# A change to a kernel

A Trainium2 kernel in raw Bass. Each change is traced through the code before it is run; then its result is given, and at the end why.

## The inputs

From the reference program:

~~~python
D_MODEL = 1024
BATCH = 1
SEQ = 512
DEPTH = 2
HEAD_DIM = 64
GRID_W = 64
BLOCK = 128
NA_HEADS = 8
NA_ROW_K = 8
NA_COL_K = 16
SW_Q_HEADS = 8
SW_KV_HEADS = 2
SW_WINDOW = 128
DIFF_HEADS = 4
N_BRANCH = 3
BRANCH_W = 512
D_FF = 2816
ROPE_THETA = 10000.0
EPS = 1e-6
NEG = -1e30
A_W = NA_HEADS * HEAD_DIM
B_QW = SW_Q_HEADS * HEAD_DIM
B_KVW = SW_KV_HEADS * HEAD_DIM
C_QKW = 2 * DIFF_HEADS * HEAD_DIM
C_VW = DIFF_HEADS * 2 * HEAD_DIM
SPLIT_SIZES = (A_W, A_W, A_W, B_QW, B_KVW, B_KVW, C_QKW, C_QKW, C_VW, N_BRANCH * D_MODEL)
IN_COLS = sum(SPLIT_SIZES)
DEPTH_2 = 1
N_META = 16
NEG_INF = -1e30
SWA_WINDOW = 128
SWA_Q_HEADS = 8
SWA_KV_HEADS = 2
SWA_GROUP = SWA_Q_HEADS // SWA_KV_HEADS
FOX_HEADS = 8
LRU_WIDTH = D_MODEL // 2
LRU_BLOCKS = 8
LRU_BLOCK_DIM = LRU_WIDTH // LRU_BLOCKS
CONV_WIDTH = 4
LRU_C = 8.0
REL_BUCKETS = 32
REL_MAX_DIST = 128
D_FF_2 = ((-(-8 * D_MODEL // 3)) + 255) // 256 * 256
IN_COLS_2 = sum(SPLIT_SIZES_2)
_drawn_inputs = setup_inputs
def setup_inputs(seed=0):
    out = dict(first_inputs(seed))
    for name, value in second_inputs(seed + 1).items():
        if name != "x":
            out[name + "_2"] = value
    return out
def setup_inputs(seed=0):
    import zlib
    import numpy as np
    out = dict(_drawn_inputs(seed))
    spreads = {}
    factors = {'sw_sink': 8.0,
     'rel_bias_table_2': 3.363,
     'norm_mix_2': 4.657,
     'swa_sinks_2': 200.0,
     'conv_b_2': 3.486,
     'lru_b_r_2': 32.579,
     'lru_b_i_2': 8.0,
     'norm_ffn_2': 7.299}
    for name, (base, spread) in spreads.items():
        noise = np.random.default_rng([zlib.crc32(name.encode()), seed]).standard_normal(out[name].shape)
        drawn = base * np.exp(spread * noise) if base else spread * noise
        out[name] = __import__('jax').numpy.asarray(drawn.astype(out[name].dtype))
    for name, factor in factors.items():
        out[name] = (out[name] * factor).astype(out[name].dtype)
    return out
~~~

## The kernel

This version passes the check below. Parts that the changes do not touch are left out, as marked.

~~~python
import math
from contextlib import ExitStack
import numpy as np
import concourse.bass as bass
from concourse import mybir
F32 = mybir.dt.float32
F32R = mybir.dt.float32r
ALU = mybir.AluOpType
ACT = mybir.ActivationFunctionType
AX = mybir.AxisListType
MUL, ADD, SUB, MAX, MIN = ALU.mult, ALU.add, ALU.subtract, ALU.max, ALU.min
P = 128
# ... lines 13 to 34 left out
def consts():
# ... lines 36 to 46 left out
    c["mask_b"] = np.where(np.abs(q + P - k) <= 128, 0.0, NEG).astype(f)
    k1 = np.arange(P)[None, :]
    c["mask_t"] = np.where(k1 <= q, 0.0, NEG).astype(f)
# ... lines 50 to 57 left out
def pack(x):
# ... lines 59 to 64 left out
    out["dn"] = np.stack([tiles_t(a) for a in (x["ffn1_w_down"][0], x["ffn2_w_down"][0], x["ffn1_w_down"][1],
                                               x["ffn2_w_down"][1], x["w_ffn_out_2"][0])])
# ... lines 67 to 111 left out
    for t, (q0, k0) in enumerate(((0, 0), (16, 8), (48, 32))):
# ... lines 113 to 116 left out
        np.copyto(out["rpb"][..., 256 * t:256 * t + 256], x["na_rpb"][:, :, dr, np.clip(dc, 0, 30)],
                  where=(kc >= start) & (kc < start + 16))
# ... lines 119 to 126 left out
    bucket = np.where(d < 16, d, np.minimum(16 + (scaled * 16).astype(np.int32), 31))
    dist = d[:, None] + P - np.arange(2 * P)[None, :]
    out["sbias"] = np.full((8, P, 2 * P), NEG, f)
    for i in range(8):
        rows = x["rel_bias_table_2"][bucket[np.clip(dist, 0, P - 1)], i // 2 + 4 * (i % 2)]
        np.copyto(out["sbias"][i], rows, where=(dist >= 0) & (dist < P))
# ... lines 133 to 139 left out
    def up(self, *events):
        self.n += 1
        for event in events:
            self.at[event] = self.n
        return self.handle, 1
# ... lines 145 to 151 left out
    def wait_ge(self, signal, *event):
        if self.counted is None:
            return
        value = self.counted[signal][event]
        if self.passed.get(signal, 0) < value:
            self.passed[signal] = value
            self.e.wait_ge(signal.handle, value)
# ... lines 159 to 304 left out
            mine += [proj("F", "q", 2, 8, [0]), proj("F", "k", 2, 12, [1, 0]), proj("F", "q", 3, 9, [1]), proj("F", "k", 3, 13, [0, 1])]
            mine += [gate(1, m, [m]) for m in range(2)]
            fills[v, "F"] = Fill(mine, [2] * 8 + [3] * 4 + [2] * 6 + [1, 0, 1, 0, 1, 1, 0, 1, 0, 1, 0, 1, 0, 1])
            for m in range(4):
                add(("xc", v, m), win, of(15 + m), 8, ring(6, 2), C2)
            for m in range(2):
                branch(1, m)
            for m in range(4):
                add(("yc", v, m), win, of(19 + m), 8, ring(6), C1)
            for m in range(2, KT):
                gate(1, m, ring(6))
                branch(1, m)
            for m in range(2):
                gate(2, m, ring(6))
            for m in range(KT):
                if m > 1:
                    gate(2, m, ring(6))
                branch(2, m)
        for m in range(KT):
            if v < 6 and m > 4:
                add(("out", v, m), "wout", (l, m), 8, [(2, 0), (1, 5), (3, 4)][m - 5], H2)
            else:
                add(("out", v, m), "wout", (l, m), 8, [(m + 3) % 6 if v < 6 else m % 6], C1)
    return jobs, pieces, cuts, fills
def key_range(i):
    return (0, X0) if i == 0 else (X0 + P * (i - 1), X0 + P * i)
class Units:
    def __init__(self, name, units, lag, per_pair):
        self.name, self.units, self.lag, self.per_pair = name, units, lag, per_pair
        self.n = len(units)
        self.wait = {"B": 5, "C": 3}.get(name, 2)
ATT = {
    "C": Units("C", [(x, j, [1, 2, 3, 4]) for x in range(4) for j in range(1, 5)], 2, 4),
    "B": Units("B", [(x, j, [i for i in (j - 1, j, j + 1) if 1 <= i <= 4]) for x in range(8) for j in range(1, 5)], 3, 8),
    "A": Units("A", [(x, j, [1, 2]) for x in range(8) for j in range(1, 5)], 3, 8),
    "S": Units("S", [(x, j, [j - 1, j]) for x in range(8) for j in range(1, 5)], 3, 8),
    "F": Units("F", [(x, j, list(range(j + 1))) for x in range(8) for j in range(1, 5)], 3, 8),
}
def span_of(st, kts):
    if st == "F":
        return 0, key_range(kts[-1])[1]
    if st == "A":
        return 0, 256
    return key_range(kts[0])[0], key_range(kts[-1])[1]
def head_of(x):
    return x // 2 + 4 * (x % 2)
def build(nc, T, OUT, CUM, VAL):
    JOBS, PIECES, CUTS, FILLS = plan()
    ctx = ExitStack()
    with ctx:
        at = [8320]
        where = {}
        def area(name, size):
            where[name] = at[0]
            at[0] += size
        def sb(name, shape, dt, offset):
            return nc.alloc_sbuf_tensor_at(name, list(shape), dt, offset=offset)
        for name, size in (("h", 8 * TW * 4), ("uh", 18688), ("ul", 18688), ("raw", 4 * 4096),
                           ("split", 4 * 8704), ("tmp", 6 * TW * 4), ("acc", TW * 4), ("rb", 2 * TW * 4),
                           ("small", 1024), ("par", 1216), ("ident", 512), ("ones", 512), ("maskt", 512),
                           ("X", 90368)):
            area(name, size)
        h = sb("h", [P, 8, TW], F32, where["h"])
        uh = sb("uh", [P, 8, 512], F32R, where["uh"])
        ul = sb("ul", [P, 8, 512], F32R, where["ul"])
        y_u = sb("y_u", [P, 8, 512], F32, where["uh"])
        uh6 = sb("uh6", [P, 8, 576], F32R, where["uh"] + 192)
        ul6 = sb("ul6", [P, 8, 576], F32R, where["ul"] + 192)
        y_u5 = sb("y_u5", [P, 8, 576], F32, where["uh"] + 192)
# ... lines 374 to 381 stand in the diff
        small = sb("small", [P, 256], F32, where["small"])
        par = sb("par", [P, NPAR + 64], F32, where["par"])
        ident = sb("ident", [P, P], F32, where["ident"])
        ones = sb("ones", [P, P], F32, where["ones"])
        maskt = sb("maskt", [P, P], F32, where["maskt"])
        X = where["X"]
        assert (X - where["split"]) % 256 == 0
        gx = sb("gx", [P, 6, 2, 512], F32R, X)
        b12 = sb("b12", [P, 1024], F32, X + 16384)
        b21 = sb("b21", [P, 1024], F32, X + 20480)
        XB = X + 24576 + 192
        bh = sb("bh", [P, 7, 1024], F32R, XB)
        bl = sb("bl", [P, 7, 1024], F32R, XB + 28672)
        bf = sb("bf", [P, 7, 1024], F32, XB + 28672)
        ws = sb("ws", [P, 2048], F32, XB + 57344)
        gu = sb("gu", [P, 4, 2, 512], F32R, where["ul"])
        gb = [sb("gb0", [P, 2, 512], F32R, XB - 192), sb("gb1", [P, 2, 512], F32R, XB + 28672 + 64)]
        stk = sb("stk", [P, 12, TW], F32R, X)
        mh = sb("mh", [P, 8, 512], F32R, X)
        ml = sb("ml", [P, 8, 512], F32R, X + 8 * 2048)
        lru = sb("lru", [P, 20, 532], F32, X)
        XV = X + 12 * TW * 4
        V = sb("V", [P, 5, 512], F32, XV)
        PT = sb("PT", [P, 5, 512], F32, XV + 10240)
        XG = XV + 20480
        gates = sb("gates", [P, 2, TW], F32, XG)
        macc = sb("macc", [P, 8, TW], F32, XG + 2 * TW * 4)
        XO = XG + 10 * TW * 4 + 128
        obh = sb("obh", [P, 4, 512], F32R, XO)
        obf = sb("obf", [P, 4, 512], F32, XO)
        obl = sb("obl", [P, 4, 512], F32R, XO + 4 * 2048)
        oblf = sb("oblf", [P, 4, 512], F32, XO + 4 * 2048)
        gate_v = sb("gate_v", [P, TW], F32, XV - 4 * X0)
        gate_p = sb("gate_p", [P, TW], F32, XV + 10240 - 4 * X0)
        stkf = sb("stkf", [P, 12, TW], F32, X)
        XT = XG + 18 * TW * 4
        assert XO + 8 * 2048 <= XT
        tb = sb("tb", [P, 2, 768], F32, XT)
        cos = sb("cos", [P, 512], F32, XT)
        sin = sb("sin", [P, 512], F32, XT + 2048)
        maskb = sb("maskb", [P, 384], F32, XT + 4096)
        sbias = sb("sbias", [P, 2, 256], F32, XT)
        cumb = sb("cumb", [P, 2, TW], F32, XT)
        ci = small[:, 216:256].rearrange("p (j h) -> p j h", h=8)
        cumt = sb("cumt", [8, TW], F32, XT + 4224)
        assert NPAR * 4 + 256 <= 1184 and XT + 6336 <= X + 90368 and XB + 65536 <= X + 90368 and at[0] <= nc.sbuf_usable_end
        PS = ctx.enter_context(nc.psum_tensor("PS", [P, 4096], F32))
        def bank(b, c0=0, c1=512):
# ... lines 430 to 441 stand in the diff
            if c in OPENERS:
                v = [v for v in range(1, 7) if c - OPENERS[c] == first_of(v)][0]
                return (S.mm, "product", v - 1, FT - 1, 7) if ffn_of(v - 1) is not None else (S.dv, "m", v - 1, 7)
            return S.mm, "cut", c - 8 if c - 4 in OPENERS else c - 4
        def u_of(v, part, k, c0, c1):
            if v == 6:
                return (uh6, ul6)[part][:, k, c0:c1]
            return (uh, ul)[part][:, k, c0 - X0:c1 - X0]
        def y_of(v, m, c0=X0, c1=TW):
            return y_u5[:, m, c0:c1] if v == 5 else y_u[:, m, c0 - X0:c1 - X0]
        HB = NPAR
        EPSC, NLAM, SUBG, C8, NC8, EPS4 = NPAR + 48, NPAR + 49, NPAR + 51, NPAR + 53, NPAR + 57, NPAR + 61
        eps, eps4 = par[:, EPSC:EPSC + 1], par[:, EPS4:EPS4 + 1]
        def pcol(name, l, i=0):
            c = PCOLS[name, l] + i
            return par[:, c:c + 1]
        def sm(k, i):
            c = 64 + (k % 8) * 16 + i
            return small[:, c:c + 1]
        GB = [gates[:, 0, :], gates[:, 1, :], gate_v[:, :], gate_p[:, :]] + [stkf[:, i, :] for i in range(8, 12)]
        def gate_buf(v, n, m):
            if (v < 6 and n == 2) or (v == 6 and n == 0):
                return macc[:, m, :]
            if v < 6:
                return GB[m] if n == 1 else [GB[0], GB[1], tmp[:, 2, :], tmp[:, 3, :]][m % 4]
            return gates[:, m % 2, :]
        def pair_slots(p):
            s = 6 * (p % 2)
            return [s, s + 3], [(s + 1, s + 2), (s + 4, s + 5)]
        def slots_of(st, p):
            if st in "CAF":
                return pair_slots(p)
            return [2 * (p % 2), 2 * (p % 2) + 1], ([(4, 5), (6, 7)] if st == "B" else [(8, 9), (10, 11)])
        def pair_of(st, x):
            return (x, None) if st == "C" else (x // 2, x % 2)
        def v_cols(st, x):
            if st in "BS":
                return slice(0, P)
            return slice(P * x, P * x + P) if st == "C" else slice(P * (x // 2), P * (x // 2) + P)
        def tiles(v):
            return [0, 1, 2, 3, 4] if v == 6 else [1, 2, 3, 4]
        def values_banks(v, st):
            if st == "F":
                return {j: 3 + i for i, j in enumerate([4, 1, 2, 3, 0])}
            return {1: 5, 2: 6, 3: 7, 4: 3} if st == "C" else {1: 6, 2: 7, 3: 5, 4: 2}
        def tokens(j):
            q0 = 0 if j == 0 else X0 + P * (j - 1)
            return slice(q0, q0 + P)
        def grid(ap):
            return ap.rearrange("p (r c) -> p r c", c=64)
        def scores_of(st, n, k0, k1):
            if st == "A":
                return tmp[:, n % 4 // 2, 256 * (n % 2) + k0:256 * (n % 2) + k1]
            return tmp[:, n % 3 if st == "C" else n % 4, k0:k1]
        def by_window(ap):
            return ap.rearrange("p (w r c) -> p w r c", r=8, c=16)
        def window(j):
            return [(0, 0, 0), (16, 8, 1), (32, 24, 1), (48, 32, 2)][j - 1]
        def window_values(j, r):
            i = 2 * j + r - 2
            return V[:, i + 1, :] if i < 4 else [PT[:, 1, :], PT[:, 2, :], V[:, 0, :], PT[:, 0, :]][i - 4]
        def cols_of(v):
            return slice(0, TW) if v == 6 else slice(X0, TW)
        def temp_of(tag):
            which, v, st, p = tag
            if st == "C" and p == 1:
                return 1 if which == "q" else 0
            if st == "C":
                return 3 if which == "q" else 4
            if st == "B":
# ... lines 512 to 601 left out
            dv = Signal(ctx.enter_context(nc.semaphore("s_dve_dense")))
# ... lines 603 to 641 left out
        def tensor_program(E):
# ... lines 643 to 1009 left out
            def weighted(v, st, u):
# ... lines 1011 to 1019 left out
                if j == 1:
                    if st == "C":
                        take(b, S.an, "c_out", v, x)
                    else:
                        take(b, S.dv, "ol", v, st, x)
                c = slice(P * (j - 1), P * j)
                if st == "A":
# ... lines 1027 to 1029 left out
                    for r in range(2):
                        i = mm(out, window_values(j, r)[:, vc], PT[:, 3 + r, c], r == 0, r == 1)
                    i.then_inc(*S.pv.up((st, v, u)))
                    return
                for a in kts:
                    i = mm(bank(b, c.start, c.stop), V[:, a, vc], PT[:, a, c], a == kts[0], a == kts[-1])
# ... lines 1036 to 1102 left out
                for m in range(KT):
                    merge(v, 2, m)
                out(v)
            warm()
            for v in range(8):
                if ffn_of(v) is not None:
                    ffn(v)
                elif v == 6:
                    mixer_2(v)
                else:
                    mixer(v)
            sums_half(7, 1)
            spread_half(7, 1)
        def scalar_program(E):
            e, cut = E.e, [0]
            def act(out, in_, f, scale=1.0, **more):
                return e.activation(out, in_, f, scale=scale, **more)
            def ahead(end):
                while cut[0] <= end:
                    c, (src, ready) = cut[0], cut_of(cut[0])
                    E.wait_ge(*ready)
                    if c >= 4:
                        E.wait_ge(*slot_free(c))
                    act(split_of(c, 0, src.shape[1])[0], src, ACT.Copy).then_inc(*S.hi.up(("hi", c)))
                    cut[0] += 1
            def ahead_half(c, i):
                s = slice(512 * i, 512 * i + 512)
                if i:
                    E.wait_ge(S.raw[c], "raw", c)
                else:
                    E.wait_ge(S.first[c], "first", c)
                act(split_of(c, s.start, s.stop)[0], raw[:, c, s], ACT.Copy).then_inc(*S.hi.up(("hi", c, i)))
                cut[0] = c + 1
            def square(kind, v, m, src, scale=1.0, c=None):
                cols = norm_cols(kind, v) if c is None else half(c)
                if m > 3:
                    E.wait_ge(S.dn, "gathered", kind, v, max(1, m - 4))
                act(tmp[:, sq_of(m), cols], src, ACT.Square, scale=scale).then_inc(
                    *S.an.up(("sq", kind, v, m) if c is None else ("sq", kind, v, m, c)))
            def prepare(v, m, c=None):
                cols = cols_of(v) if c is None else half_operand(v, c)
                act(u_of(v, 0, m, cols.start, cols.stop), h[:, m, cols], ACT.Identity, scale=pcol(*PRE[v], m)).then_inc(
                    *S.an.up(*(("uh", v, m, i) for i in ((0, 1) if c is None else (c,)))))
            def root(v):
                a, z = tiles(v)[0], 5
                E.wait_ge(S.dn, "eps")
                E.wait_ge(S.st, "sums", "pre", v)
                act(small[:, 16 + a:16 + z], bank(6, a, z), ACT.Sqrt, scale=1.0 / D, bias=eps).then_inc(
                    *S.an.up(("sd", "pre", v)))
            def root_half(v, c):
                a, z = HALVES[c][0], HALVES[c][1] + 1
                E.wait_ge(S.st, "sums", "post", v, c)
                act(small[:, 20 + a:20 + z], bank(6, a, z), ACT.Sqrt, scale=(1.0 if v == 7 else 4.0) / D,
                    bias=eps if v == 7 else eps4).then_inc(
                    *S.an.up(("sd", "post", v, c)))
            def spread(v):
                E.wait_ge(S.st, "rb", "pre", v)
                act(rb[:, 0, X0:TW], bank(7), ACT.Copy).then_inc(*S.an.up(("rb", "pre", v)))
                if v == 6:
                    E.wait_ge(S.st, "rb0", "pre", v)
                    act(rb[:, 0, 0:X0], bank(6, 64, 80), ACT.Copy).then_inc(*S.an.up(("rb0", "pre", v)))
            def boundary(v):
                held, p0 = held_of(v), first_of(v + 1)
                mixed = ffn_of(v) is None
                def last(job, c):
                    m, o = job.tag[2], bank(job.banks[c], 0, 256)
                    if not mixed:
                        E.wait_ge(S.dv, "ev", job.tag, c)
                        square("post", v, m, y_of(v, m, half(c).start, half(c).stop), 1.0, c)
                        return
# ... lines 1173 to 1179 stand in the diff
                root_half(v, 0)
                for m in range(KT):
                    E.wait_ge(S.dn, "h", v, m, 0)
                    if v == 5:
                        E.wait_ge(S.x[m], "meta", m)
                    prepare(v + 1, m, 0)
                    if m in ((1, 2, 3) if mixed else (2, 3, 4)):
                        last(held[m - (1 if mixed else 2)], 1)
                    if m == (4 if mixed else 5):
                        root_half(v, 1)
                        ahead(p0 + 3)
                for m in range(KT):
                    E.wait_ge(S.dn, "h", v, m, 1)
                    prepare(v + 1, m, 1)
                    if m < 4:
                        square("pre", v + 1, m, h[:, m, cols_of(v + 1)])
                for m in range(4, KT):
                    square("pre", v + 1, m, h[:, m, cols_of(v + 1)])
                ahead(p0 + 5)
            def ffn(v):
                p0 = first_of(v)
                ahead(p0 + 5)
                root(v)
                ahead(p0 + 6)
                spread(v)
                def silu(f, event):
                    z = tmp[:, f % 2, X0:TW]
                    E.wait_ge(S.dv, *event)
                    act(z, z, ACT.Silu).then_inc(*S.aa.up(("silu", v, f)))
                def high_g(f):
                    E.wait_ge(S.dv, "gated", v, f)
                    act(g_tile(f)[0], tmp[:, 2 + f % 2, X0:TW], ACT.Copy).then_inc(*S.aa.up(("gh", v, f)))
                def high(i):
                    E.wait_ge(*made(v, i))
                    act(bh[:, i, :], (b21 if i == 2 else bf[:, i, :])[:, :], ACT.Copy).then_inc(*S.aa.up(("operand", v, i)))
                def copy(f, i, product):
                    b = pair_banks(f)[(0, 1, 0, 3)[i]]
                    E.wait_ge(S.mm, "product", v, f, product)
                    if f > PLAIN:
                        E.wait_ge(S.dv, ("c11", "c22", "c12", "c21")[i], v, f - 1)
                    act(copy_at(i), bank(b, 0, 256), ACT.Copy).then_inc(*S.aa.up(("copy", v, f, i)))
                def silu_plain(f):
                    silu(f, ("ev", ("gate", v, f), 0))
                def part(m, c):
                    job = JOBS["part", v, m, c]
                    ahead(reach(job))
                    if c == 0:
                        E.wait_ge(S.mm, "job", job.tag, 0)
                        act(y_of(v, m), bank(job.banks[0]), ACT.Copy).then_inc(*S.aa.up(("part", job.tag)))
                silu_plain(0)
                silu_plain(1)
                ahead(p0 + 7)
                silu_plain(2)
                high_g(0)
                high_g(1)
                ahead(p0 + 8)
                high_g(2)
                silu_plain(3)
                ahead(p0 + 9)
                high(0)
                ahead(p0 + 10)
                high(2)
                high_g(3)
                ahead(p0 + 11)
                high(1)
                high(4)
                high(3)
                for m in range(KT):
                    part(m, 0)
                    if m == 3:
# ... lines 1250 to 1341 left out
            def values(v, st, before):
# ... lines 1343 to 1346 left out
                for j in tiles(v):
                    r = slice(0, 16 if j == 0 else P)
                    E.wait_ge(S.mm, "vv", v, st, j)
                    if j == 0:
                        E.wait_ge(S.dv, "zero")
                    act((PT if st == "A" else V)[r, j, :], bank(vb[j])[r], ACT.Copy, scale=small[r, 8 + j:9 + j]).then_inc(
                        *S.aa.up(("vv", v, st, j)))
            def values_turned(v, st, before):
# ... lines 1355 to 1357 left out
                act(V[:, 1:5, 0:P], bank(6).rearrange("p (j d) -> p j d", d=P), ACT.Copy).then_inc(
                    *S.aa.up(("vv", v, st, 1)))
                if v == 6:
                    E.wait_ge(S.tp, "vv", v, st, 0)
                    E.wait_ge(S.dv, "zero")
                    act(V[0:16, 0, 0:P], bank(7, 0, P)[0:16], ACT.Copy).then_inc(*S.aa.up(("vv", v, st, 0)))
# ... lines 1364 to 1393 left out
            def turned(v, st, u):
# ... lines 1395 to 1400 left out
                if 0 in kts:
                    b0, c0 = (b, 384) if st == "S" else (2, 0)
                    E.wait_ge(S.tp, "pt" if st == "S" else "pt0", v, st, u)
                    E.wait_ge(S.dv, "zero")
                    act(PT[0:16, 0, P * (j - 1):P * j], bank(b0, c0, c0 + P)[0:16, :], ACT.Copy).then_inc(
# ... lines 1406 to 1411 left out
                act(PT[:, a + to:z + to, P * (j - 1):P * j],
                    bank(b, P * (a - 1), P * (z - 1)).rearrange("p (i q) -> p i q", q=P), ACT.Copy).then_inc(
                    *S.pt.up(("pt", v, st, u)))
            def outputs(v, st, u):
# ... lines 1416 to 1424 left out
                if j == 4:
# ... lines 1426 to 1429 left out
                    act(obh[rows, t, :], bank(b)[rows, :], ACT.Copy).then_inc(*S.an.up(("oh", v, st, x)))
# ... lines 1431 to 1611 left out
            E.wait_ge(S.par, "par")
            for m in range(KT):
                if m in (0, 1, 4, 5):
                    ahead_half(m % 4, m // 4)
                E.wait_ge(S.x[m], "x", m)
                prepare(0, m)
            ahead(2)
            for m in range(4):
                square("pre", 0, m, h[:, m, X0:TW])
            ahead(3)
            for m in range(4, KT):
                square("pre", 0, m, h[:, m, X0:TW])
            for v in range(8):
                if ffn_of(v) is not None:
                    ffn(v)
                elif v == 6:
                    mixer_2(v)
                else:
                    mixer(v)
            finish()
        def vector_program(E):
            e, cut, turned = E.e, [0], {}
            tt, ts, stt = e.tensor_tensor, e.tensor_scalar, e.scalar_tensor_tensor
            def ahead(end):
                while cut[0] <= end:
                    c, (src, _) = cut[0], cut_of(cut[0])
                    n = src.shape[1]
                    E.wait_ge(S.hi, "hi", c)
                    hi, lo = split_of(c, 0, n)
                    tt(lo, src, hi, SUB).then_inc(*S.lo.up(("lo", c)))
                    cut[0] += 1
            def ahead_half(c, i):
                s = slice(512 * i, 512 * i + 512)
                E.wait_ge(S.hi, "hi", c, i)
                hi, lo = split_of(c, s.start, s.stop)
                tt(lo, raw[:, c, s], hi, SUB).then_inc(*S.lo.up(("lo", c, i), *([("lo", c)] if i else [])))
                cut[0] = c + 1
            def gather(kind, v, m, c=None):
                if m == 0:
                    return
                cols = norm_cols(kind, v) if c is None else half(c)
                mine = () if c is None else (c,)
                E.wait_ge(S.an, "sq", kind, v, m, *mine)
                n = NORMS.index((kind, v))
                if m == 1 and n:
                    k = NORMS[n - 1]
                    E.wait_ge(S.st, "sums", *k, *((1,) if k[0] == "post" else ()))
                if m > 1:
                    E.wait_ge(S.dn, "gathered", kind, v, m - 1, *(mine if m == 6 else ()))
                events = [("gathered", kind, v, m, *mine)]
                if m == 6 and kind == "post":
                    events += [("acc", kind, v, i) for i in ((0, 1) if c is None else (c,))]
                elif m == 7:
                    events += [("acc", kind, v)]
                tt(acc[:, cols], tmp[:, 2, cols] if m == 1 else acc[:, cols], tmp[:, sq_of(m), cols], ADD).then_inc(
                    *S.dn.up(*events))
            def low(v, m, c=None):
                cols = cols_of(v) if c is None else half_operand(v, c)
                E.wait_ge(S.an, "uh", v, m, c or 0)
                a, z = cols.start, cols.stop
                stt(u_of(v, 1, m, a, z), h[:, m, cols], pcol(*PRE[v], m), u_of(v, 0, m, a, z), MUL, SUB).then_inc(
                    *S.dn.up(*(("u", v, m, i) for i in ((0, 1) if c is None else (c,)))))
            def rstd(v):
                j0 = tiles(v)[0]
                E.wait_ge(S.an, "sd", "pre", v)
                e.reciprocal(small[:, 8 + j0:13], small[:, 16 + j0:21]).then_inc(*S.dn.up(("rt", "pre", v)))
            def rstd_half(v, c):
                a, z = HALVES[c][0], HALVES[c][1] + 1
                E.wait_ge(S.an, "sd", "post", v, c)
                e.reciprocal(small[:, 24 + a:24 + z], small[:, 20 + a:20 + z]).then_inc(*S.dn.up(("rt", "post", v, c)))
# ... lines 1682 to 1688 stand in the diff
                    if job is not held[0]:
                        gather("post", v, job.tag[2] - 1, 0)
                rstd_half(v, 0)
                for c in range(2):
                    cols = half(c)
                    for m in range(KT + 1):
                        if c == 0 and not mixed and m in (2, 3, 4):
                            add_part(held[m - 2], 1)
                        if c == 0 and m == (4 if mixed else 5):
                            for job in held[:-1]:
                                gather("post", v, job.tag[2], 1)
                        elif c == 0 and m == (6 if mixed else 7):
                            rstd_half(v, 1)
                        if m < KT:
                            E.wait_ge(S.st, "rb", "post", v, c)
                            late = c if m in [job.tag[2] for job in held] else 0
                            if mixed:
                                E.wait_ge(S.aa, "y", v, m, late)
                            else:
                                E.wait_ge(S.dv, "ev", ("dn", v, m), late)
                            if m > 1:
                                E.wait_ge(S.dn, "h", v, m - 2, c)
                            r = tmp[:, m % 2, cols]
                            stt(r, y_of(v, m, cols.start, cols.stop), pcol(*POST[v], m), spread_bank(c), MUL, MUL).then_inc(
                                *S.dn.up(("res", v, m, c)))
                            E.wait_ge(S.dn, "res", v, m, c)
                            tt(h[:, m, cols], h[:, m, cols], r, ADD).then_inc(*S.dn.up(("h", v, m, c)))
                        if m:
                            low(v + 1, m - 1, c)
                ahead(p0 + 3)
                for m in range(1, KT):
                    gather("pre", v + 1, m)
                ahead(p0 + 5)
            def add_part(job, c=0):
                _, v, m = job.tag[:3]
                c0, cn = job.chunks[c]
                E.wait_ge(S.mm, "job", job.tag, c)
                if job.kind == "dn":
                    E.wait_ge(S.dv, "ev", ("part", v, m, 2), 0)
                    if v == 7:
                        E.wait_ge(S.dv, "both", m)
                elif job.tag[3] == 1:
                    E.wait_ge(S.aa, "part", ("part", v, m, 0))
                else:
                    E.wait_ge(S.dv, "ev", ("part", v, m, 1), 0)
                last = job.kind == "dn" and v == 7
                y = h[:, m, c0:c0 + cn] if last else y_of(v, m, c0, c0 + cn)
                i = tt(y, bank(job.banks[c], 0, cn), y, ADD)
                if last:
                    i.then_inc(*S.dn.up(("wr", v, m, c)))
                else:
                    i.then_inc(*S.dv.up(("ev", job.tag, c)))
            def both(m):
                E.wait_ge(S.dv, "ev", ("part", 7, m, 2), 0)
                tt(h[:, m, X0:TW], h[:, m, X0:TW], y_of(7, m), ADD).then_inc(*S.dv.up(("both", m)))
            def evacuate(job, v, only=None):
                kind, tag = job.kind, job.tag
                for c, (c0, cn) in enumerate(job.chunks):
                    if only not in (None, c):
                        continue
                    ps, r = bank(job.banks[c], 0, cn), rb[:, 0, c0:c0 + cn]
                    E.wait_ge(S.mm, "job", tag, c)
                    E.wait_ge(S.an, "rb", "pre", v)
                    if v == 6:
                        E.wait_ge(S.an, "rb0", "pre", v)
                    if kind == "q":
                        i = stt(tmp[:, temp_of(tag), c0:c0 + cn], ps, 0.125, r, MUL, MUL)
                    elif kind == "k":
                        i = tt(tmp[:, temp_of(tag), c0:c0 + cn], ps, r, MUL)
                    elif kind == "t":
# ... lines 1759 to 1777 left out
            def ffn(v):
                order = [JOBS[a, v, f] for f in range(PLAIN) for a in ("gate", "up")]
                p0 = first_of(v)
                ahead(p0 + 6)
# ... lines 1782 to 1786 left out
                def up(job):
                    f = job.tag[2]
                    E.wait_ge(S.mm, "job", job.tag, 0)
                    E.wait_ge(S.pl, "z", v, f)
                    if f > 1:
                        E.wait_ge(S.dv, "g", v, f - 2)
                    tt(tmp[:, 2 + f % 2, X0:TW], bank(job.banks[0]), tmp[:, f % 2, X0:TW], MUL).then_inc(
                        *S.dv.up(("ev", job.tag, 0), ("gated", v, f)))
# ... lines 1795 to 1872 left out
                ahead(p0 + 7)
                low_g(0)
                low_g(1)
                ahead(p0 + 8)
# ... lines 1877 to 1882 left out
                ahead(p0 + 9)
                scaled(6)
                scaled(7)
                ahead(p0 + 10)
# ... lines 1887 to 1889 left out
                ahead(p0 + 11)
# ... lines 1891 to 1976 left out
            def lambdas():
# ... lines 1978 to 1984 left out
                e.tensor_reduce(small[:, 0:4].rearrange("p (l a) -> p l a", l=2), pr, AX.X, ADD).then_inc(*S.dn.up(("lv",)))
# ... lines 1986 to 2085 left out
            def maximum(v, st, n):
                x, j, kts = ATT[st].units[n]
                if st == "C":
                    for s in range(2):
                        k = 2 * n + s
                        E.wait_ge(S.sc, st, v, n, s)
                        e.tensor_reduce(sm(k, 1), bank((2, 4, 5)[k % 3]), AX.X, MAX, negate=True).then_inc(
# ... lines 2093 to 2103 left out
                if st == "F":
# ... lines 2105 to 2112 left out
                    e.tensor_reduce(sm(n, 1), ee, AX.X, MAX, negate=True).then_inc(*S.sx.up(("ng", v, st, n)))
# ... lines 2114 to 2156 left out
            def rest(v, st, u):
                x, j, kts = ATT[st].units[u]
                t, rows = x // 2, slice(64 * (x % 2), 64 * (x % 2) + 64)
                if j == 4:
                    b = 3 if st == "F" else (3, 2)[x % 2]
                    E.wait_ge(S.an, "oh", v, st, x)
                    tt(obl[rows, t, :], bank(b)[rows], obh[rows, t, :], SUB).then_inc(
                        *S.dv.up(("ol", v, st, x), *([("ob", v, BRANCH[st], t)] if x % 2 else [])))
# ... lines 2165 to 2243 left out
                E.wait_ge(S.dv, "c_l2", v)
                stt(small[:, 32:48], small[:, 192:208], P * 1e-6, small[:, 32:48], MUL, ADD).then_inc(*S.dv.up(("c_var", v)))
                E.wait_ge(S.an, "c_sd", v)
                e.reciprocal(small[:, 32:48], small[:, 32:48]).then_inc(*S.dv.up(("c_rt", v)))
                def diagonal(x):
                    E.wait_ge(S.dv, "c_rt", v)
                    if x > 1:
                        E.wait_ge(S.st, "c_n", v, x - 2)
                    for j in range(4):
                        i = ts(tmp[:, x % 2, X0 + P * j:X0 + P * j + P], ident[:, :], small[:, 32 + 4 * x + j:33 + 4 * x + j],
                               None, MUL)
                    i.then_inc(*S.dv.up(("c_diag", v, x)))
                def scale(x):
                    E.wait_ge(S.st, "c_n", v, x)
                    E.wait_ge(S.an, "c_out", v, x)
                    stt(GB[4 + x][:, X0:TW], obf[:, x, :], par[:, SUBG + layer_of(v):SUBG + layer_of(v) + 1],
                        bank(6 + (x + 1) % 2), MUL, MUL).then_inc(*S.dv.up(("c_n", v, x)))
                def low_c(x):
                    E.wait_ge(S.an, "c_oh", v, x)
                    tt(obl[:, x, :], GB[4 + x][:, X0:TW], obh[:, x, :], SUB).then_inc(*S.dv.up(("ob", v, 2, x)))
                diagonal(0)
                diagonal(1)
                k, q = ("k", v, "B", 0), ("q", v, "B", 0)
                late = [q, ("t", v, "B"), ("g", v, 1, 0), ("g", v, 1, 1)]
                rope(JOBS[k], v)
                for x in range(4):
                    ahead(reach(JOBS[late[x]]))
                    if x == 1:
                        stack(k)
                    if x == 0:
                        rope(JOBS[q], v)
                    else:
                        evacuate(JOBS[late[x]], v)
                    if x == 2:
                        stack(q)
                    for y in ((0,), (1,), (2, 3), ())[x]:
                        scale(y)
                        if y < 2:
                            diagonal(y + 2)
                        if y:
                            low_c(y - 1)
                low_c(3)
                for m in range(KT):
                    merge(v, 2, m)
                for kc in range(4):
                    ahead(reach(JOBS["v", v, "A", kc]))
                attention(v, "B", FILLS[v, "B"])
                q, k = ("q", v, "A", 0), ("k", v, "A", 0)
                ahead(reach(JOBS[q]))
                evacuate(JOBS[q], v)
                ahead(reach(JOBS[k]))
                evacuate(JOBS[k], v)
                stack(q)
                for m in range(KT):
                    merge(v, 1, m)
                    if m == 0:
                        stack(k)
                attention(v, "A", FILLS[v, "A"])
                for m in range(KT):
                    merge(v, 0, m)
                out(v)
            def cumulate():
                z = tmp[0:8, 0, :]
                ones_, b = cumb[0:8, 0, :], cumb[0:8, 1, :]
                E.wait_ge(S.dv, "ev", ("fl", 6), 1)
                c = PCOLS["foxb", 2]
                ts(z, z, par[0:8, c:c + 1], None, ADD).then_inc(*S.dn.up(("fl",)))
                E.wait_ge(S.dn, "fl")
                yield from log_sigmoid("cum", z, ones_, b, acc[0:8, :], tmp[0:8, 1, :], z)
                e.memset(ones_, 1.0).then_inc(*S.dn.up(("fl1",)))
                E.wait_ge(S.dn, "fl1")
                e.tensor_tensor_scan(cumt[:, :], ones_, z, 0.0, MUL, ADD).then_inc(*S.dv.up(("cum",)))
            def mixer_2(v):
                E.wait_ge(S.mm, "job", ("dn", 5, 7), 1)
                e.memset(V[:, 0, :], 0.0)
                e.memset(PT[:, 0, :], 0.0).then_inc(*S.dv.up(("zero",)))
                rstd(v)
                k, q = ("k", v, "S", 0), ("q", v, "S", 0)
                evacuate(JOBS[k], v)
                evacuate(JOBS[q], v)
                ahead(reach(JOBS["g", v, 0, 1]))
                stack(k)
                ahead(reach(JOBS["g", v, 0, 2]))
                evacuate(JOBS["g", v, 0, 0], v)
                stack(q)
                evacuate(JOBS["g", v, 0, 1], v)
                ahead(reach(JOBS["t", v, "S"]))
                evacuate(JOBS["g", v, 0, 2], v)
                evacuate(JOBS["t", v, "S"], v)
                attention(v, "S", FILLS[v, "S"])
                E.wait_ge(S.tp, "pt", v, "S", 31)
                ahead(reach(JOBS["fl", v]))
                evacuate(JOBS["fl", v], v)
                side = cumulate()
                next(side)
                for p in range(2):
                    q, k = ("q", v, "F", p), ("k", v, "F", p)
                    ahead(reach(JOBS[q]))
                    evacuate(JOBS[q], v)
                    next(side)
                    if p:
                        stack(("k", v, "F", 0))
                    ahead(reach(JOBS[k]))
                    stack(q)
                    evacuate(JOBS[k], v)
                    next(side, None)
                ahead(reach(JOBS["v", v, "F", 0]))
                stack(k)
                for kc in range(1, 4):
                    next(side, None)
                    ahead(reach(JOBS["v", v, "F", kc]))
                for _ in side:
                    pass
                attention(v, "F", FILLS[v, "F"])
                E.wait_ge(S.pv, "F", v, 31)
                e.memset(lru[:, 0:4, 0:3], 0.0).then_inc(*S.dv.up(("pad",)))
                def convolve(m):
                    cw, cv = PCOLS["convw", 2], lru[:, 4 + m, 0:TW]
                    E.wait_ge(S.dv, "pad")
                    E.wait_ge(S.dv, "ev", ("xc", v, m), 1)
                    ts(cv, lru[:, m, 0:TW], par[:, cw + m:cw + m + 1], pcol("convb", 2, m), MUL, ADD).then_inc(
                        *S.dv.up(("conv", m, 0)))
                    for i in range(1, 4):
                        E.wait_ge(S.dv, "conv", m, i - 1)
                        stt(cv, lru[:, m, i:i + TW], par[:, cw + 4 * i + m:cw + 4 * i + m + 1], cv, MUL, ADD).then_inc(
                            *S.dv.up(("conv", m, i), *([("conv", m)] if i == 3 else [])))
                for m in range(4):
                    ahead(reach(JOBS["xc", v, m]))
                    evacuate(JOBS["xc", v, m], v)
                    if m:
                        convolve(m - 1)
                convolve(3)
                merge(v, 1, 0)
                merge(v, 1, 1)
                def room(m):
                    E.wait_ge(S.aa, "decay", m)
                    tt(tmp[:, m, :], lru[:, 8 + m, 0:TW], lru[:, 8 + m, 0:TW], MUL).then_inc(*S.dv.up(("a2", m)))
                    E.wait_ge(S.dv, "a2", m)
                    stt(tmp[:, m, :], tmp[:, m, :], 1.0, lru[:, m, 0:TW], ADD, MUL).then_inc(*S.dv.up(("room", m)))
                def scan(m):
                    E.wait_ge(S.aa, "room", m)
                    E.wait_ge(S.pl, "gated", m)
                    tt(tmp[:, m, :], tmp[:, m, :], lru[:, 12 + m, 0:TW], MUL).then_inc(*S.dv.up(("in", m)))
                    E.wait_ge(S.dv, "in", m)
                    e.tensor_tensor_scan(lru[:, 12 + m, 0:TW], lru[:, 8 + m, 0:TW], tmp[:, m, :], 0.0, MUL, ADD).then_inc(
                        *S.dv.up(("scan", m)))
                def gelu(m, step):
                    b, y = tmp[:, 4 + m % 2, X0:TW], lru[:, 4 + m, X0:TW]
                    if step == 1:
                        job = JOBS["yc", v, m]
                        E.wait_ge(S.st, "lg", m, 1, 1)
                        E.wait_ge(S.pl, "gated", m)
                        evacuate(job, v)
                        E.wait_ge(S.dv, "ev", job.tag, 0)
                        tt(b, y, y, MUL).then_inc(*S.dv.up(("gelu", m, "y2")))
                        E.wait_ge(S.dv, "gelu", m, "y2")
                        ts(b, b, 0.044715, 1.0, MUL, ADD).then_inc(*S.dv.up(("gelu", m, "c")))
# ... lines 2401 to 2601 left out
        def sync_program(E):
# ... lines 2603 to 2626 left out
            def values_out(v):
                for j in range(1, 5):
                    E.wait_ge(S.aa, "vv", v, "A", j)
                    e.dma_start(VAL[P * (j - 1):P * j, :], PT[:, j, :]).then_inc(*S.vw.land(("values", v)))
# ... lines 2631 to 2726 left out
~~~

## The check

Each version is built for the chip and then run in the instruction-level simulator with its race detector on. The run must end, and the outputs must be finite and agree with the reference within bounds. A version can fail by a data race, a semaphore race, a deadlock, NaN or inf, wrong values, a read of memory that it has not written, or a refusal by the build. The simulator fills memory that was never written with NaN and refuses most reads of bytes that still belong to an earlier tile.

## Change 1, to the kernel above

~~~diff
--- before.py
+++ after.py
@@ -374,8 +374,8 @@
         raw = sb("raw", [P, 4, 1024], F32, where["raw"])
         wh = sb("wh", [P, 4, 1088], F32R, where["split"])
         wl = sb("wl", [P, 4, 1088], F32R, where["split"] + 4 * 4352)
-        oh = sb("oh", [P, 3, 1088], F32R, where["X"] + 57600)
-        ol = sb("ol", [P, 3, 1088], F32R, where["X"] + 57600 + 3 * 4352)
+        oh = sb("oh", [P, 4, 1088], F32R, where["X"] + 32768)
+        ol = sb("ol", [P, 4, 1088], F32R, where["X"] + 57600)
         tmp = sb("tmp", [P, 6, TW], F32, where["tmp"])
         acc = sb("acc", [P, TW], F32, where["acc"])
         rb = sb("rb", [P, 2, TW], F32, where["rb"])
@@ -430,12 +430,13 @@
             return PS[:, 512 * b + c0:512 * b + c1]
         def first_of(v):
             return min(j.first for j in JOBS.values() if j.tag[1] == v)
-        OPENERS = {first_of(v) + i: i for v in range(1, 7) for i in range(3)}
+        OPENERS = {first_of(v) + i: i for v in range(1, 7) for i in range(4)}
         HALVED = {j.first for j in JOBS.values() if j.chunks == H2}
         HALVED |= {j.first for j in JOBS.values() if j.kind == "pair" and (j.tag[2] == PLAIN or j.tag[2] - 1 in PART_AT)}
         def split_of(c, a, z):
             if c in OPENERS:
-                return oh[:, OPENERS[c], 16 + a:16 + z], ol[:, OPENERS[c], 16 + a:16 + z]
+                o = 0 if OPENERS[c] > 2 else 16
+                return oh[:, OPENERS[c], o + a:o + z], ol[:, OPENERS[c], o + a:o + z]
             o = 16 if c in HALVED else 0
             return wh[:, c % 4, o + a:o + z], wl[:, c % 4, o + a:o + z]
         def slot_free(c):
@@ -1173,7 +1174,7 @@
                     E.wait_ge(S.mm, "job", job.tag, c)
                     square("post", v, m, o, 0.5, c)
                     act(y_of(v, m, half(c).start, half(c).stop), o, ACT.Copy).then_inc(*S.aa.up(("y", v, m, c)))
-                ahead(p0 + 2)
+                ahead(p0 + 3)
                 act(small[:, 48:49], eps, ACT.Sqrt)
                 for job in held:
                     last(job, 0)
@@ -1682,7 +1683,7 @@
             def boundary(v):
                 held, p0 = held_of(v), first_of(v + 1)
                 mixed = ffn_of(v) is None
-                ahead(p0 + 2)
+                ahead(p0 + 3)
                 for job in held:
                     if not mixed:
                         add_part(job, 0)
~~~

### Trace

1. Hunks in order.
 - Hunk 1: `oh` moves from X+57600 to X+32768 and grows from 3 to 4 slots. `ol` moves from X+57600+13056 to X+57600, also with 4 slots.
 - Hunk 2: `OPENERS` gains index 3 for v = 1..6. `split_of` uses column offset 0 for index 3 and 16 for the others. `slot_free` changes through membership in `OPENERS`.
 - Hunk 3: scalar `boundary` cuts ahead to p0+3 instead of p0+2.
 - Hunk 4: vector `boundary` does the same for the low parts.

2. Byte map. `rb[:, 0, 0:X0]` takes `bank(6, 64, 80)`, so X0 = 16. `X0:TW` takes a whole bank of 512, so TW = 528 and a TW row is 2112 bytes. A slot of `oh` is 1088*4 = 4352 bytes.
 - `oh`: X+32768 to X+50176, with slots at 32768, 37120, 41472 and 45824.
 - `ol`: X+57600 to X+75008.
 - `mh`, `ml`: X to X+32768.
 - XV = X+25344. `V` runs to X+35584, and `PT` runs from X+35584 to X+45824.
 - XG = X+45824. `gates` runs to X+50048, `macc` to X+66944. XO = X+67072.
 - FFN side: `gx` X to X+24576; `gb0` X+24576 to X+28672; XB = X+24768; `bh` to X+53440; `bl` to X+82112; `gb1` X+53504 to X+57600.
 No allocation end moves, so space is unaffected.

3. Does slot 3 reach into `macc`? Its allocation ends at X+50176, 128 bytes past the start of `macc`. With `o = 0 if OPENERS[c] > 2`, a full 1024-column piece ends at 45824+4096 = X+49920, below X+50048. No used byte of slot 3 overlaps `macc`.

4. Do the `wh` slots still rotate correctly? For c = p0+3 the piece now goes to `oh`. For c = p0+7, c-4 = p0+3 is in `OPENERS`, so the wait is on `"cut", c - 8` = p0-1. That is the last piece to use `wh` slot (p0+7)%4. For p0+4..p0+6 the wait remains on p0-4..p0-2. This closes with `c - 8 if c - 4 in OPENERS else c - 4`.

5. Opener writes after a mixer. The wait is `(S.dv, "m", v - 1, 7)`, the last merge. `out` then reads `mh` and `ml`, which end exactly at X+32768, where `oh` starts. The two areas touch without overlapping. `V`, `PT` and `gates` precede that merge in the mixer's flow; the body of `merge` is left out, so the last reader of `gates` cannot be checked line by line.

6. Opener writes after an FFN. The wait is `(S.mm, "product", v - 1, FT - 1, 7)`. The new `oh` lies inside `bh`, whose named use is operands of the products. The down projection's named tile areas are `gx`, `gu`, `gb0` and `gb1`: X+24576, X+28672 and the range 53504..57600 are all outside both `oh` and `ol`. The places of `copy_at` and the body of `g_tile` are left out, so nothing rests on them.

7. The other direction: who writes over `oh` after it is filled and before TensorE reads it? For an ordinary mixer, `values` writes `V` or `PT` only after `E.wait_ge(S.mm, "vv", v, st, j)`. The Trainium skill's TensorE page states that MATMULs start and complete in program order, so matmuls issued before that event have finished. Whether all four openers precede it depends on the left-out plan, so v = 1 and v = 4 stay open on that point.

8. The transition v = 5 to v = 6 has an early writer of a different kind. `mixer_2` on VectorE begins:
 `E.wait_ge(S.mm, "job", ("dn", 5, 7), 1)`
 `e.memset(V[:, 0, :], 0.0)`
 `e.memset(PT[:, 0, :], 0.0).then_inc(*S.dv.up(("zero",)))`
 `V[:, 0, :]` covers X+25344 to X+27392, which is clear of `oh`. `PT[:, 0, :]` covers XV+10240 = X+35584 to X+37632.

9. Does that range hold opener data? With `OPENERS` for v = 6, the first piece sits in slot 0 with offset 16: bytes X+32832 to X+36928 for a 1024-column piece. The second sits in slot 1: X+37184 to X+41280. The memset covers 35584..36928 of the first, which are piece columns 688 to 1023, and 37184..37632 of the second, which are columns 0 to 111. `jobs` of 8 K-tiles use 8*128 = 1024 columns, so both ranges are live weights.

10. When are those bytes written and read? In `boundary(5)` ScalarE runs `ahead(p0 + 3)` and writes the high parts. VectorE runs its own `ahead(p0 + 3)`, which waits on `S.hi`, so the high parts are already there when VectorE reaches `mixer_2(6)`. TensorE reads them in the first projections of v = 6, which need the `u` of v = 6. The last `low(v + 1, m - 1, c)` calls, that is `low(6, 7, 0)` and `low(6, 7, 1)`, precede the memset in VectorE's program.

11. Is the memset held until TensorE has finished those pieces? Its only preceding wait in `mixer_2` is `("dn", 5, 7), 1`, the last down projection of v = 5, which comes before any matmul of v = 6. Waits inside `boundary(5)` are on norms, `h`, residual parts and `S.hi`; the later `ahead(p0 + 5)` also waits only for ScalarE's high parts. ScalarE's `slot_free` for p0+4 and p0+5 asks for cuts p0-4 and p0-3, both pieces of v = 5. No chain leads through a "cut" of p0 or p0+1. The first wait on a v = 6 projection, in `evacuate(JOBS[k], v)`, comes after the memset.

12. Is TensorE instead held behind the zeroing? If it were, it would multiply by zeroed high weights, which is wrong too. On the printed lines, TensorE's needs are the pieces and `u`, both signalled before the memset. The read and the memset are therefore unordered. Before the change `oh` and `ol` occupied X+57600 to X+83712, so `PT[:, 0, :]` touched neither; the move creates the overlap.

13. Other early writes in v = 6: gate branch 0 goes to `macc[:, m, :]`. Row 0 starts at X+50048, past the used part of slot 3, as step 3 shows. Row 3 spans X+56384 to X+58496 and meets `ol` slot 0, but its evacuation waits for its own later TensorE job. This adds no fault.

14. Weighing: slot rotation and the FFN tiles hold on the printed lines. The decisive fault is the `PT[:, 0, :]` memset against TensorE's reads of `oh` slots 0 and 1 at v = 6, two engines with no semaphore between them. Values may also be corrupted, but the race detector should report the unordered access first. The forecast is a data race in SBUF.

Verdict before the run: it fails with a data race (chance of passing: 4 in 100).

### Result

The version failed with a data race.

~~~text
RaceCondition: Single-core race (core 0)
WRITE(PT_84) without proper synchronization with prior op READ(oh_59) which is PE instruction #14737, but this WRITE is only synchronized with PE instructions through #14713.
Prior Instruction I-16816 :  PE Matmult out=[dt.float32@PS_set+1280:[[4096, 128], [1, 256]]] in=[dt.float32r@ul6_54_set+272:[[4608, 128], [1, 256]], dt.float32r@oh_59_set+1104:[[4352, 128], [1, 128]]] start_tensor_calc=False stop_tensor_calc=False tile_size=(128, 128) tile_position=(0, 0) 
Current Instruction I-34894 : DVE Memset out=[dt.float32@PT_84_set:[[2560, 128], [1, 512]]] mode=Const constant=0  update:S[s_dve_dense]++1
~~~

## Trying a fix

Steps 8 to 11 found this. `oh_59` offset 1104 is slot 1 (1088 + 16), read by PE #14737; the `PT_84` memset is ordered only through #14713. The zeroing must follow the v = 6 jobs reading slots 0 and 1, yet precede the turned values that wait for "zero".

~~~diff
--- before.py
+++ after.py
@@ -2317,6 +2317,4 @@
             def mixer_2(v):
                 E.wait_ge(S.mm, "job", ("dn", 5, 7), 1)
-                e.memset(V[:, 0, :], 0.0)
-                e.memset(PT[:, 0, :], 0.0).then_inc(*S.dv.up(("zero",)))
                 rstd(v)
                 k, q = ("k", v, "S", 0), ("q", v, "S", 0)
@@ -2331,4 +2329,6 @@
                 ahead(reach(JOBS["t", v, "S"]))
                 evacuate(JOBS["g", v, 0, 2], v)
+                e.memset(V[:, 0, :], 0.0)
+                e.memset(PT[:, 0, :], 0.0).then_inc(*S.dv.up(("zero",)))
                 evacuate(JOBS["t", v, "S"], v)
                 attention(v, "S", FILLS[v, "S"])
~~~

Before the moved memsets, VectorE has waited on `S.mm` for both projections and three gate jobs, which likely use the opener pieces. `values_turned` needs the later "t" evacuation before it waits for "zero", so no cycle appears there. No area or increment total changes. The remaining risks are a left-out waiter on "zero" and another early writer over the moved `oh`, in the mixers or in the FFN, that the first race hid. Chance of passing: 77 in 100.

The patched version passed the check.

The run confirms that the moved zeroing closes the race on `PT[:, 0, :]` and that no hidden fault stops the check; the patched version was not run on a chip. It is a cure: the memsets now follow `"job"` waits of v = 6. It gives up the early zeroing, and possibly adds order, since waiting for the third gate job may be later than needed. That the opener pieces feed these jobs rests on the left-out plan, as the forecast's "likely" admits. The forecast's point that `values_turned` needs the "t" evacuation before it waits for "zero" also rests partly on left-out lines, the first lines of `values_turned` and the TensorE program; the run that ends shows only that no deadlock arises.

## Why change 1 failed

The deciding rule is that two engines are ordered only through semaphores, as the Trainium skill's architecture page states. Its TensorE page adds that matmuls complete in program order, so a wait on a later job also covers the reads before it. The wait in front of the memset named a job of v = 5 and covered nothing of v = 6. Before the change the address alone protected these lines: `oh` and `ol` both began at X+57600 or later, clear of `PT[:, 0, :]`. A chip would be exposed too: zeroed weights could enter the product.

The trace in hindsight. Steps 8 to 11 decided it, and they hold: the byte range, the live columns and the one wait. The message names slot 1 alone, so it does not show whether the slot 0 reads of step 9 raced as well; the patch orders both if, as is likely, the first jobs use them. Step 2 is false where it says that no allocation end moves: the end of `oh` moves from X+70656 to X+50176 and that of `ol` from X+83712 to X+75008. Its conclusion that space is unaffected holds, because both stay inside the `X` area. The doubts in steps 5 to 7 rest on the left-out `merge`, plan, `g_tile` and `copy_at`; the patched version keeps the same areas and passes, so the check finds no fault there. Step 12 rests TensorE's needs on printed lines, but the TensorE lines that issue the projections are left out; that the memset is not ordered after the read is shown by the message.

To carry over. When a staging buffer is moved over another phase's tiles and filled earlier, compare its live bytes with every write of that other phase that can follow the staging, an early memset included, and check that semaphore waits, direct or through other engines, order each overlapping write after the last read of the staged data.
